# A change to a kernel

A Trainium2 kernel in raw Bass. Each change is traced through the code before it is run; then its result is given, and at the end why.

## The inputs

From the reference program:

~~~python
D_MODEL = 1024
BATCH = 1
SEQ = 256
DEPTH = 2
GRID_W = 64
CTX_LEN = 256
N_EVEN = (DEPTH + 1) // 2
N_ODD = DEPTH // 2
MLA_HEADS = 8
QK_NOPE_DIM = 64
QK_ROPE_DIM = 32
QK_HEAD_DIM = QK_NOPE_DIM + QK_ROPE_DIM
V_HEAD_DIM = 64
Q_LORA_RANK = 384
KV_LORA_RANK = 256
QK_SCALE = QK_HEAD_DIM ** -0.5
ROPE_BASE = 10000.0
BLOCK_Q = 128
CONV_GROUPS = 8
CONV_GROUP_DIM = 64
CONV_DIM = CONV_GROUPS * CONV_GROUP_DIM
CONV_WIDTH = 3
CONV_OFFSET = Q_LORA_RANK + KV_LORA_RANK + QK_ROPE_DIM
IN_PROJ_DIM = CONV_OFFSET + 3 * CONV_DIM
MIX_OUT_DIM = MLA_HEADS * V_HEAD_DIM + CONV_DIM
FOURIER_GROUPS = 4
FOURIER_GROUP_DIM = D_MODEL // FOURIER_GROUPS
D_FF = ((8 * D_MODEL + 3 * 256 - 1) // (3 * 256)) * 256
EPS = 1e-6
POOL_WINDOWS = (2, 4, 8, 16)
POOL_GROUP = 64
POOL_WIDTH = POOL_GROUP * len(POOL_WINDOWS)
ATTN_HEADS = 4
ATTN_HEAD_DIM = 64
ATTN_WIDTH = ATTN_HEADS * ATTN_HEAD_DIM
IDX_HEADS = 8
IDX_DIM = 64
TOPK_MAX = 256
Q_BLOCK = 128
HGRN_HEADS = 4
HGRN_EXPAND = 128
def setup_inputs(seed=0):
    out = dict(first_inputs(seed))
    for name, value in second_inputs(seed + 1).items():
        if name != "x":
            out[name + "_2"] = value
    return out
def setup_inputs(seed=0):
    import zlib
    import numpy as np
    out = dict(_drawn_inputs(seed))
    spreads = {}
    factors = {'ctx': 3.344,
     'norm2_g': 3.248,
     'q_norm_g': 8.0,
     'kv_norm_g': 8.0,
     'q_gain': 8.0,
     'k_gain': 8.0,
     'b_ada_2': 4.918,
     'pool_scale_2': 8.0,
     'hgrn_lb_2': 8.0,
     'hgrn_norm_g_2': 28.252,
     'rel_bias_2': 2.987}
    for name, (base, spread) in spreads.items():
        noise = np.random.default_rng([zlib.crc32(name.encode()), seed]).standard_normal(out[name].shape)
        drawn = base * np.exp(spread * noise) if base else spread * noise
        out[name] = __import__('jax').numpy.asarray(drawn.astype(out[name].dtype))
    for name, factor in factors.items():
        out[name] = (out[name] * factor).astype(out[name].dtype)
    return out
~~~

## The kernel

This version passes the check below. Parts that the changes do not touch are left out, as marked.

~~~python
from contextlib import ExitStack
import numpy as np
import concourse.bass as bass
from concourse import mybir
ALU = mybir.AluOpType
ACT = mybir.ActivationFunctionType
F32 = mybir.dt.float32
AX = mybir.AxisListType.X
P = 128
T = 256
D = 1024
KD = D // P
# ... lines 13 to 25 left out
BUCKETS, MAX_DIST = 32, 128
# ... lines 27 to 34 left out
RAW = 4
MODC = 3 * D
ADA_N = MODC // P
FIRST_GATE = 2 * D // P
FIRST_N = FIRST_GATE // 2
BY_PE = (1, 3, 5, 7)
# ... lines 41 to 53 left out
CHUNKS = KF // 2 - RAW // 2
FINAL_BY_ACT = 6
PAIRS = [2, 2, 2, 2, 2, 1]
HALF = 3 * P
HIDDEN_SUMS = 4 + 4 * CHUNKS
SLOTS = 3
SLOT = 4096
NBANK = 3
# ... lines 62 to 66 left out
VC, NVEC = {}, 0
for _name, _n in (("norm_g", 32), ("q_norm", 3), ("kv_norm", 2), ("q_gain", 2), ("conv", 12), ("ln_g", 48),
                  ("ln_b", 48), ("pool_scale", 4), ("lb", 8), ("hgrn_norm", 8)):
    VC[_name] = NVEC
# ... lines 71 to 74 left out
        self.name, self.src, self.nb, self.cols, self.first = name, src, nb, cols, first
        self.unit0, self.per = unit0, per
def build(nc, I, out, stop=10, dbg=None):
    subs = SUBS[:stop]
    with ExitStack() as ctx:
        def sb(name, shape):
            return ctx.enter_context(nc.sbuf_tensor(name, shape, F32))
        def sem(name):
            return ctx.enter_context(nc.semaphore(name))
        ring = [sb(f"ring{i}", [P, SLOT]) for i in range(SLOTS)]
        ada_ring = [sb(f"ada_ring{i}", [P, D]) for i in range(ADA_SLOTS)]
        crow = sb("crow", [P, 2, D])
        sums = sb("sums", [P, 3, 24])
        sums_ctx = sb("sums_ctx", [P, 16])
        x = sb("x", [P, KD, T])
        xc = sb("xc", [P, KD, T])
        sq = sb("sq", [P, KD, T])
# ... lines 92 to 97 left out
        yab = sb("yab", [P, 4, T])
        sil = sb("sil", [P, 2, T])
# ... lines 100 to 102 left out
        cols = sb("cols", [P, 3, KD])
        csil = sb("csil", [P, 3, KD])
        ada_b = sb("ada_b", [P, 10, 24])
        mod = sb("mod", [P, 24])
        modc = sb("modc", [P, 16])
        vec = sb("vec", [P, NVEC])
        small = sb("small", [P, 64])
        lbv = sb("lbv", [P, 8, HH])
        ones = sb("ones", [P, P])
# ... lines 112 to 116 left out
        work = sb("work", [P, 2, T])
        top8 = sb("top8", [P, 16])
        raw_cols = sb("raw_cols", [P, 16])
        lin = [ctx.enter_context(nc.psum_tensor(f"lin{i}", [P, 512], F32)) for i in range(NBANK)]
        pstat = ctx.enter_context(nc.psum_tensor("pstat", [P, 512], F32))
        pa = [ctx.enter_context(nc.psum_tensor(f"small_ps{i}", [P, 512], F32)) for i in range(4)]
        keys_second = [pstat, pstat, pa[0], pa[1]]
        bias_rows = nc.dram_tensor("bias_rows", [AH, P * 512 + 512], F32, kind="Internal").ap()
        s_weights = [sem(f"weights_in_slot{i}") for i in range(SLOTS)]
        s_ada_dma = [sem(f"ada_weights_in_slot{i}") for i in range(ADA_SLOTS)]
        s_ada_used = sem("ada_blocks_used")
        s_crow_dma = sem("crow_dma")
        s_silu_rows = sem("silu_rows")
        s_unit = sem("units_summed")
        s_taken_by_act, s_taken_by_dve = sem("units_taken_by_act"), sem("units_taken_by_dve")
        s_act_chain = sem("act_chain")
        s_ada_first_dma = [sem(f"first_ada_weights_in_slot{i}") for i in range(FIRST_N)]
# ... lines 134 to 153 left out
        s_dve_chain = sem("dve_chain")
# ... lines 155 to 210 left out
        s_silu_out_gate = sem("silu_out_gate")
        s_squares = sem("squares")
# ... lines 213 to 218 stand in the diff
        s_folded = sem("folded")
        s_raw_scaled = sem("raw_scaled")
# ... lines 221 to 264 left out
        def nth(eng, s, times=1):
            key = (str(eng.engine), s.num)
            followed[key] = followed.get(key, 0) + times * (16 if s.num in by_dma else 1)
            return followed[key]
# ... lines 269 to 272 left out
        def phase(s, name, src, nb, width, units, taker):
            first = phases[-1].first + phases[-1].nb if phases else 0
# ... lines 275 to 314 left out
        by_name = {ph.name: ph for ph in phases}
# ... lines 316 to 414 left out
        def hidden_place(pair):
            return ([yab[:, 0:2], yab[:, 2:4], att[:, 6:8]] + [xc[:, 2 * n:2 * n + 2] for n in range(4)]
                    + [rec[:, 10 + 2 * n:12 + 2 * n] for n in range(3)] + [sil[:, 0:2]])[pair].rearrange("p a b -> p (a b)")
# ... lines 418 to 422 left out
        def first_weights(n):
            place = (big[:, 0:8], big[:, 8:16], big[:, 16:24], proj[:, 0:8], proj[:, 8:16], proj[:, 16:24],
                     h[:], rec[:, 0:8])[n]
            return place.rearrange("p a b -> p (a b)")
# ... lines 427 to 443 stand in the diff
                        sp.dma_start(dst, src).then_inc(s_tables_dma, 16)
                if n == 3:
                    sp.dma_start(x[:], I["x"]).then_inc(s_x_dma, 16)
            def load(ph, i, j):
                n, slot = ph.first + j, (ph.first + j) % SLOTS
                if not isinstance(i, int):
# ... lines 450 to 455 stand in the diff
                for j in range(min(SLOTS, ph.nb)):
                    load(ph, 0, j)
                if ph.name == (0, "in_a"):
                    sp.dma_start(rec[:, 8:16], I["ctx"]).then_inc(s_ctx_dma, 16)
                    sp.dma_start(crow[:, 1], I["crow"][:, 1]).then_inc(s_crow2_dma, 16)
                if whole > 1:
                    with sp.Fori(1, whole) as i:
                        for j in range(SLOTS):
                            load(ph, i, j)
                for b in range(whole * SLOTS, ph.nb):
                    load(ph, b // SLOTS, b % SLOTS)
                if ph.name == (0, "in_b"):
                    for dst, src in ((masks[:], I["masks"]), (causal[:], I["causal"]), (poolw[:], I["poolw"])):
                        sp.dma_start(dst, src).then_inc(s_mixer_tables_dma, 16)
                if ph.name == (0, "wo"):
                    sp.wait_ge(s_rope_tables_used, nth(sp, s_rope_tables_used))
                    sp.wait_ge(s_bias_rows_dma, nth(sp, s_bias_rows_dma, AH))
                    for a in range(AH):
                        for tt in range(TT):
                            at = 255 - P * tt
                            src = bias_rows[a, at:at + P * 511].rearrange("(p s) -> p s", s=511)[:, 0:T]
                            sp.dma_start(bias[:, a, tt, :], src).then_inc(s_bias_dma, 16)
            for k in range(0, KD, 2):
                if k < FINAL_BY_ACT:
                    sp.wait_ge(s_x_new, k + 2)
                else:
                    sp.wait_ge(s_final_tiles, KD - FINAL_BY_ACT)
                sp.dma_start(out[:, k:k + 2], x[:, k:k + 2]).then_inc(s_result_dma, 16)
            sp.wait_ge(s_result_dma, nth(sp, s_result_dma, KD // 2))
        @block.gpsimd
        def _(pool):
            pool.memset(ones[:], 1.0).then_inc(s_fills, 1)
            pool.memset(eps[:, 0:1], 1e-6).then_inc(s_fills, 1)
            pool.memset(eps[:, 1:2], 1e-5).then_inc(s_fills, 1)
            pool.wait_ge(s_ada_first_dma[FIRST_N - 1], 16)
            ada_issued = [0]
            def ada_issue(used):
                while ada_issued[0] < min(used + ADA_SLOTS, ADA_N * len(subs) - FIRST_GATE):
# ... lines 494 to 497 left out
                    pool.dma_start(ada_ring[n % ADA_SLOTS][:], I["ada"][n]).then_inc(s_ada_dma[n % ADA_SLOTS], 16)
            def combine(ph, f, j):
                n, done = ph.first + RAW // 2 + j, f * CHUNKS + j
                if j:
                    pool.wait_ge(s_fourth_product, done - 1)
                    pool.wait_ge(s_sixth_product, done)
# ... lines 504 to 507 left out
                pool.wait_ge(s_weights[n % SLOTS], (n // SLOTS + 1) * 16)
# ... lines 509 to 513 left out
            def combine_result(s, f, b):
# ... lines 515 to 523 left out
                pool.wait_ge(s_weights[n % SLOTS], (n // SLOTS + 1) * 16)
# ... lines 525 to 529 left out
            for s, kind in enumerate(subs):
                if kind == "ffn":
# ... lines 532 to 535 left out
                    for j in range(1 if centred_late(s) else 0, CHUNKS):
                        combine(by_name[s, "w13"], f, j)
# ... lines 538 to 541 left out
        def _(act):
            A = nc.scalar.activation
            def take(u, pairs):
                act.wait_ge(s_unit, (u) + 1)
                for dst, lo, hi, p0, p1 in pairs:
                    src = lin[u % NBANK][p0:p1, lo:hi]
                    if len(dst.shape) == 3:
                        src = src.rearrange("p (a b) -> p a b", a=dst.shape[1])
                    ins = A(dst, src, ACT.Copy)
# ... lines 551 to 559 stand in the diff
                    act.wait_ge(s_bias_row_summed, nth(act, s_bias_row_summed))
                    rows = tok[:].rearrange("p a b -> p (a b)")[:, a * 512:(a + 1) * 512]
                    A(rows, pa[a][:], ACT.Copy).then_inc(s_bias_row_taken, 1)
# ... lines 563 to 568 left out
            def deviation(e=0):
                act.wait_ge(s_sums_over_features, nth(act, s_sums_over_features))
                A(sd[:], pstat[:, 0:T], ACT.Sqrt, scale=1.0 / D, bias=eps[:, e:e + 1]).then_inc(s_deviation, 1)
            def squares(dst, src, last_unit=None):
                for k in range(0, KD, 2):
                    if last_unit is not None:
                        act.wait_ge(*taken(last_unit - (KD - 1) + k + 1))
                    A(dst[:, k:k + 2], src[:, k:k + 2], ACT.Square).then_inc(s_squares, 1)
            def col(name, n=0):
                return vec[:, VC[name] + n:VC[name] + n + 1]
            def fold_in(s, before):
# ... lines 580 to 582 left out
                if s < len(subs):
                    for k in range(KD):
                        act.wait_ge(*taken(before - (KD - 1) + k))
                        A(fold[:, k, 0:T], x[:, k], ACT.Copy, scale=fold_gain[:, k:k + 1]).then_inc(s_folded, 1)
                        if not centred and k % 2:
                            A(sq[:, k - 1:k + 1], x[:, k - 1:k + 1], ACT.Square).then_inc(s_fold_squares, 1)
                if centred:
                    for k in range(0, KD, 2):
                        act.wait_ge(s_x_centred, nth(act, s_x_centred))
                        A(sq[:, k:k + 2], xc[:, k:k + 2], ACT.Square).then_inc(s_fold_squares, 1)
# ... lines 593 to 599 left out
            def mla(s):
                u = unit0[s, "in_a"]
                def latent(u, parts, squared):
                    act.wait_ge(s_unit, u + 1)
                    for dst, lo, hi, gain in parts:
                        src = lin[u % NBANK][:, lo:hi]
                        if len(dst.shape) == 3:
                            src = src.rearrange("p (a b) -> p a b", a=dst.shape[1])
# ... lines 608 to 645 left out
                for n in range(4):
                    un, tt, half = unit0[s, "uq"] + n, n // 2, n % 2
# ... lines 648 to 706 left out
            def mix(s):
# ... lines 708 to 751 left out
                A(proj[:, HQ:HQ + 4], proj[:, HQ:HQ + 4], ACT.Silu).then_inc(s_silu_q, 1)
# ... lines 753 to 758 left out
                A(sq[:, 4:6], pa[0][:].rearrange("p (a b) -> p a b", a=2), ACT.Copy).then_inc(s_far_scores, 1)
# ... lines 760 to 784 left out
                A(proj[:, HG:HG + 4], proj[:, HG:HG + 4], ACT.Silu).then_inc(s_silu_out_gate, 1)
# ... lines 786 to 816 left out
                    A(big[:, 2 * m:2 * m + 2], lin[(ug + m) % NBANK][:].rearrange("p (a b) -> p a b", a=2),
                      ACT.Sigmoid).then_inc(s_taken_by_act, 1)
# ... lines 819 to 830 stand in the diff
                        act.wait_ge(s_first_rows, nth(act, s_first_rows))
                        A(first_rows(i), lin[i][0:2], ACT.Copy).then_inc(s_first_rows_taken, 1)
                if not folded(s) and not spectral(s):
                    act.wait_ge(s_modulation_ready, nth(act, s_modulation_ready))
                    for k in range(KD):
                        shift, scale = mod[:, k:k + 1], mod[:, 8 + k:9 + k]
                        if s < FIRST2:
                            act.wait_ge(s_x_scaled, nth(act, s_x_scaled))
                            A(h[:, k], xc[:, k], ACT.Identity, bias=shift).then_inc(s_h_ready, 1)
# ... lines 840 to 842 left out
                if kind == "mla":
                    act.wait_ge(s_ctx_dma, nth(act, s_ctx_dma))
                    squares(sq, rec[:, 8:16])
# ... lines 846 to 852 left out
                    A(crow[:, 1], crow[:, 1], ACT.Silu).then_inc(s_silu_rows, 1)
                    mla(s)
                if kind == "ffn":
                    u0 = unit0[s, "w13"]
                    f = ffn_before(s)
                    for n in range(RAW):
                        if n >= 2:
                            act.wait_ge(*taken(u0 + n - 2))
                        if folded(s) and n < RAW:
                            act.wait_ge(s_raw_scaled, nth(act, s_raw_scaled))
                            A(sil[:, n % 2], raw_pair(n)[:, 0], ACT.Silu, bias=raw_shift(n, 0)).then_inc(s_silu, 1)
# ... lines 864 to 869 left out
                        else:
                            act.wait_ge(s_unit, (u0 + n) + 1)
                            A(sil[:, n % 2], lin[(u0 + n) % NBANK][:, 0:T], ACT.Silu).then_inc(s_silu, 1)
                    for j in range(CHUNKS + 1):
# ... lines 874 to 878 left out
                        if j:
                            act.wait_ge(s_second_gate, nth(act, s_second_gate))
                            A(second_gate, second_gate, ACT.Silu).then_inc(s_second_gate_silu, 1)
                            act.wait_ge(s_hidden_turned, nth(act, s_hidden_turned))
                            at = RAW + 2 * (j - 1)
                            A(big[:, at:at + 2], pstat[:].rearrange("p (a b) -> p a b", a=2), ACT.Copy).then_inc(s_hidden_kept, 1)
                        if j < CHUNKS:
                            act.wait_ge(s_first_gate, nth(act, s_first_gate))
                            A(first_gate, first_gate, ACT.Silu).then_inc(s_first_gate_silu, 1)
# ... lines 888 to 890 left out
                if kind == "fourier":
                    u = unit0[s, "dft"]
                    for n in range(8):
                        if n == 5:
                            act.wait_ge(s_sums_over_features, nth(act, s_sums_over_features))
                            A(token_deviation, pstat[:, 0:TT], ACT.Sqrt, scale=1.0 / D, bias=eps[:, 0:1]).then_inc(s_deviation, 1)
# ... lines 897 to 922 left out
        def _(dve):
# ... lines 924 to 974 left out
            def combine_result_twice(s, b):
                ph, i = result_block(s, b)
                slot, made = (ph.first + i) % SLOTS, ffn_before(s) * (CHUNKS + len(PAIRS)) + CHUNKS + b
# ... lines 978 to 1059 left out
            def keep_modulation(s):
                dve.wait_ge(s_ada_used, ADA_N * (s + 1) - FIRST_GATE)
# ... lines 1062 to 1077 stand in the diff
                    ps = lin[2][:, c:16:2].rearrange("p (n m) -> p n m", m=2)
                    total = total.rearrange("p (n m) -> p n m", m=2)[:, BY_PE[0]:8:2]
# ... lines 1080 to 1082 left out
            def fold_gains(s):
# ... lines 1084 to 1086 left out
                shift, scale = ada_b[:, s, 0:8], ada_b[:, s, 8:16]
                g = VC["norm_g"] + 8 * s if s < FIRST2 else VC["ln_g"] + 8 * (s - FIRST2 - 1)
                V.scalar_tensor_tensor(fold_gain, scale, 1.0, vec[:, g:g + 8], ALU.add, ALU.mult).then_inc(s_dve_chain, 1)
                if s < FIRST2:
                    V.tensor_copy(fold_shift, shift).then_inc(s_dve_chain, 1)
                else:
                    b = VC["ln_b"] + 8 * (s - FIRST2 - 1)
                    V.tensor_scalar(next_gain, vec[:, g:g + 8], ALPHA, None, ALU.mult)
                    V.tensor_scalar(next_shift, vec[:, b:b + 8], ALPHA, None, ALU.mult)
                    V.scalar_tensor_tensor(fold_shift, scale, 1.0, vec[:, b:b + 8], ALU.add, ALU.mult).then_inc(s_dve_chain, 1)
# ... lines 1097 to 1102 left out
            def fold_statistics(s):
                if s > FIRST2:
                    dve.wait_ge(s_mean_sums, nth(dve, s_mean_sums))
                    if s < len(subs):
                        V.tensor_scalar(minus_mean, pa[2][:, 0:T], -1.0 / D, None, ALU.mult).then_inc(s_dve_chain, 1)
# ... lines 1108 to 1114 left out
                V.tensor_tensor(sq[:, 0:4], sq[:, 0:4], sq[:, 4:8], ALU.add).then_inc(s_dve_chain, 1)
                dve.wait_ge(s_dve_chain, nth(dve, s_dve_chain))
                V.tensor_tensor(sq[:, 0:2], sq[:, 0:2], sq[:, 2:4], ALU.add).then_inc(s_squares_added, 1)
# ... lines 1118 to 1121 left out
            def scale_token_table(s):
# ... lines 1123 to 1126 left out
                dve.wait_ge(s_weights[ph.first % SLOTS], (ph.first // SLOTS + 1) * 16)
# ... lines 1128 to 1130 left out
            def scaled_tiles(s):
                for k in range(KD):
                    V.tensor_tensor(xc[:, k], (xc if s > FIRST2 else x)[:, k], rstd[:], ALU.mult).then_inc(s_x_scaled, 1)
# ... lines 1134 to 1157 left out
            def modulation(s):
                if folded(s) or spectral(s):
                    V.tensor_copy(mod[:, 16:24], ada_b[:, s, 16:24]).then_inc(s_dve_chain, 1)
# ... lines 1161 to 1164 left out
                        dve.wait_ge(s_dve_chain, nth(dve, s_dve_chain))
                    return
# ... lines 1167 to 1182 stand in the diff
                    V.tensor_scalar(gate, gate, 1.0, 0.5 if subs[s] == "ffn" else 1.0, ALU.add, ALU.mult).then_inc(s_dve_chain, 1)
# ... lines 1184 to 1189 stand in the diff
                dve.wait_ge(s_rstd_made, nth(dve, s_rstd_made))
            def prepare_residual(s):
# ... lines 1192 to 1196 left out
            final_sum, final_squares = yab[:, 0], yab[:, 1]
            def final_first_tiles():
                dve.wait_ge(s_mean_sums, nth(dve, s_mean_sums))
                for k in range(0, KD - 2, 2):
                    V.scalar_tensor_tensor(xc[:, k:k + 2], pa[2][:, 0:T].unsqueeze(1).broadcast_to([P, 2, T]), -1.0 / most,
                                           x[:, k:k + 2], ALU.mult, ALU.add).then_inc(s_x_centred, 1)
                V.scalar_tensor_tensor(xc[:, KD - 2], pa[2][:, 0:T], -1.0 / most, x[:, KD - 2],
# ... lines 1204 to 1210 left out
                V.tensor_tensor(final_squares, sq[:, 0], sq[:, KD - 2], ALU.add).then_inc(s_dve_chain, 1)
                dve.wait_ge(s_dve_chain, nth(dve, s_dve_chain))
            def final_last_tile(u):
# ... lines 1214 to 1217 left out
                V.tensor_tensor(final_sum, final_sum, xc[:, KD - 1], ALU.add).then_inc(s_final_parts, 1)
                dve.wait_ge(s_fold_squares, nth(dve, s_fold_squares))
                V.tensor_tensor(final_squares, final_squares, sq[:, KD - 1], ALU.add).then_inc(s_final_parts, 1)
            def final_norm():
                mean = sq[:, 3].unsqueeze(1).broadcast_to([P, 2, T])
                dve.wait_ge(s_final_mean, 1)
                V.tensor_scalar(sq[:, 3], pstat[:, 0:T], -1.0 / D, None, ALU.mult).then_inc(s_final_mean_taken, 1)
                dve.wait_ge(s_final_mean_taken, 1)
                for k in range(0, KD, 2):
                    V.tensor_tensor(xc[:, k:k + 2], xc[:, k:k + 2], mean, ALU.add).then_inc(s_x_centred, 1)
# ... lines 1228 to 1234 left out
                for k in range(KD):
                    V.tensor_tensor(xc[:, k], xc[:, k], rstd[:], ALU.mult).then_inc(s_x_scaled, 1)
                dve.wait_ge(s_x_scaled, tiles_scaled(len(subs)) + KD)
                for k in range(FINAL_BY_ACT, KD):
                    g, b = VC["ln_g"] + 8 * (len(subs) - 1 - FIRST2) + k, VC["ln_b"] + 8 * (len(subs) - 1 - FIRST2) + k
                    V.tensor_scalar(x[:, k], xc[:, k], vec[:, g:g + 1], vec[:, b:b + 1], ALU.mult, ALU.add).then_inc(s_final_tiles, 1)
# ... lines 1241 to 1263 left out
            def mla(s):
# ... lines 1265 to 1289 left out
                for n in range(4):
                    tt, half = n // 2, n % 2
# ... lines 1292 to 1386 left out
            def mix(s):
# ... lines 1388 to 1415 left out
                def largest(rounds):
                    for r in rounds:
                        for tt in range(TT):
                            src = sil[:, tt] if r == 0 else work[:, tt]
# ... lines 1420 to 1475 left out
                for n in range(LEVEL_STEPS):
# ... lines 1477 to 1487 left out
                    else:
                        V.tensor_tensor(q_l, q, xc[:, 4:8], ALU.mult)
                        V.tensor_tensor(k_l, key, xc[:, 0:4], ALU.mult).then_inc(s_level_ready, 1)
# ... lines 1491 to 1495 left out
                for tt in range(TT):
# ... lines 1497 to 1504 left out
                    V.tensor_tensor(lg, lg, sil[:, tt].unsqueeze(1).broadcast_to([P, AH, T]), ALU.add).then_inc(s_dve_chain, 1)
# ... lines 1506 to 1526 left out
                for m in range(KD):
# ... lines 1528 to 1539 left out
                    dve.wait_ge(s_dve_chain, nth(dve, s_dve_chain))
                    ins = V.tensor_tensor(h[:, m], att[:, 0], att[:, 2], ALU.add)
# ... lines 1542 to 1548 stand in the diff
                                    gain_rows[:, 64 * w:64 * w + 64].unsqueeze(1).broadcast_to([P, TT, 64]), ALU.mult)
                V.memset(qk_gain, 1.0).then_inc(s_dve_chain, 1)
                dve.wait_ge(s_dve_chain, nth(dve, s_dve_chain))
                V.tensor_tensor(qk_gain[0:NOPE], vec[0:NOPE, VC["q_gain"]:VC["q_gain"] + 1],
                                vec[0:NOPE, VC["q_gain"] + 1:VC["q_gain"] + 2], ALU.mult).then_inc(s_dve_chain, 1)
                dve.wait_ge(s_dve_chain, nth(dve, s_dve_chain))
                lb = [vec[:, VC["lb"] + HH * l:VC["lb"] + HH * l + HH] for l in range(DEPTH)]
                V.tensor_tensor(lbv[:, 0], lb[0], lb[1], ALU.max).then_inc(s_dve_chain, 1)
                dve.wait_ge(s_dve_chain, nth(dve, s_dve_chain))
                V.tensor_tensor(lbv[:, 1], lb[0], lbv[:, 0], ALU.subtract).then_inc(s_dve_chain, 1)
                dve.wait_ge(s_dve_chain, nth(dve, s_dve_chain))
                V.tensor_tensor(lbv[:, 2], lb[1], lbv[:, 0], ALU.subtract).then_inc(s_dve_chain, 1)
                dve.wait_ge(s_dve_chain, nth(dve, s_dve_chain))
                V.tensor_copy(lbv[:, 3], lbv[:, 0]).then_inc(s_bound_logits, 1)
            def bounds_finished():
# ... lines 1564 to 1575 left out
                dve.wait_ge(s_dve_chain, nth(dve, s_dve_chain))
                V.tensor_scalar(lbv[:, 6:8], lbv[:, 6:8], -1.0, 1.0, ALU.mult, ALU.add).then_inc(s_dve_chain, 1)
# ... lines 1578 to 1586 stand in the diff
                    first_sums()
                    modulation(0)
                    dve.wait_ge(s_x_dma, nth(dve, s_x_dma))
                elif folded(s) or spectral(s):
                    fold_statistics(s)
                elif s < FIRST2:
# ... lines 1593 to 1600 left out
                elif s < FIRST2 and not spectral(s):
                    for k in range(KD):
                        V.scalar_tensor_tensor(xc[:, k], x[:, k], mod[:, 8 + k:9 + k], rstd[:], ALU.mult, ALU.mult)\
                         .then_inc(s_x_scaled, 1)
                elif not spectral(s):
                    dve.wait_ge(s_h_ready, tiles_of_h_before(s + 1))
# ... lines 1607 to 1612 stand in the diff
                        V.scalar_tensor_tensor(rec[:, 8 + k], rec[:, 8 + k], modc[:, 8 + k:9 + k], yab[:, 0],
                                               ALU.mult, ALU.mult).then_inc(s_x_scaled, 1)
# ... lines 1615 to 1617 left out
                if kind == "fourier":
                    ada(ADA_IN_FOURIER)
                    u = unit0[s, "dft"] + 8
                    for n in range(4):
# ... lines 1622 to 1634 left out
                        first = h[:, 2 * n:2 * n + 2, 0:1]
                        V.tensor_tensor(first, first, pa[2][:, 2 * n:2 * n + 2].unsqueeze(2), ALU.add).then_inc(s_taken_by_dve, 1)
# ... lines 1637 to 1678 left out
        def _(pe):
            mm = nc.tensor.matmul
            def slot_of(ph, i, j):
                n = ph.first + j
                pe.wait_ge(s_weights[n % SLOTS], (i + (n // SLOTS + 1)) * 16)
                return ring[n % SLOTS]
            def bank(u, i=0, per=0):
                if isinstance(i, int):
                    u, i = u + i * per, 0
                    if u >= NBANK:
                        pe.wait_ge(*taken(u - NBANK))
                    return lin[u % NBANK]
                s, n = taken(u - NBANK)
                pe.wait_ge(s, i * per + n)
                return lin[u % NBANK]
            def tile_sum(dst, w, at, nk, rhs, m=P, step=None):
                for k in range(nk):
                    lo = at + k * (step or m)
                    ins = mm(dst, w[:, lo:lo + m], rhs(k), start=k == 0, stop=k == nk - 1)
                return ins
# ... lines 1699 to 1702 left out
            def squares_summed():
                for k in range(KD):
                    if k % 2 == 0:
                        pe.wait_ge(s_squares, nth(pe, s_squares))
                    ins = mm(pstat[:, 0:T], ones[:], sq[:, k], start=k == 0, stop=k == KD - 1)
                ins.then_inc(s_sums_over_features, 1)
# ... lines 1709 to 1714 left out
            def folded_squares_summed():
# ... lines 1716 to 1718 left out
                ins.then_inc(s_sums_over_features, 1)
            def token_squares_summed():
# ... lines 1721 to 1724 left out
                ins.then_inc(s_sums_over_features, 1)
            def mean_summed():
                pe.wait_ge(s_tiles_added, nth(pe, s_tiles_added, KD - 1))
                mm(pa[2][:, 0:T], ones[:], rstd[:], start=True, stop=True).then_inc(s_mean_sums, 1)
# ... lines 1729 to 1755 left out
                    tiles_merged[0] += 1
                return h[:, k]
# ... lines 1758 to 1765 stand in the diff
                        ins.then_inc(s_first_rows, 1)
            def first_turned():
                for i in range(len(BY_PE)):
# ... lines 1769 to 1775 left out
            def project(s, name, rhs):
                ph = by_name[s, name]
                nk = ph.cols // (ph.per * P)
                for i, j in blocks(pe, ph):
                    w = slot_of(ph, i, j)
                    for c in range(ph.per):
                        b = bank(ph.unit0 + j * ph.per + c, i, SLOTS * ph.per)
                        tile_sum(b[:, 0:T], w, c * nk * P, nk, rhs).then_inc(s_unit, 1)
# ... lines 1784 to 1840 left out
            def results(s):
# ... lines 1842 to 1855 left out
                for b, pairs in enumerate(PAIRS):
                    last = b == len(PAIRS) - 1
# ... lines 1858 to 1892 left out
                ph = by_name[s, "w2d"]
                for m in (6, 7):
                    w = slot_of(ph, 0, m - 6)
                    pe.wait_ge(s_result_added, 7 * f + (2, 7)[m - 6])
                    for k in range(KF):
                        if m == 6 and k in (8, 14, 20):
                            turn_results((k - 8) // 6)
                        if s + 1 == len(subs) and m == KD - 1 and k == KF // 2:
                            pe.wait_ge(s_tiles_added, nth(pe, s_tiles_added, KD - 2))
                            mm(pa[2][:, 0:T], ones[:], rstd[:], start=True, stop=True).then_inc(s_mean_sums, 1)
                        ins = mm(lin[(u + m) % NBANK][:, 0:T], w[:, k * P:(k + 1) * P], big[:, k], start=k == 0, stop=k == KF - 1)
                    ins.then_inc(s_unit, 1)
                pe.wait_ge(*taken(u + 5))
            def mla(s):
# ... lines 1907 to 1917 stand in the diff
                tile_sum(b[:, 0:T], w, 3 * KD * P, KD, lat)
                tile_sum(b[:, T:2 * T], w, 3 * KD * P, KD, con).then_inc(s_unit, 1)
                w = slot_of(by_name[s, "in_b"], 0, 0)
                b = bank(u + 3)
                keys, ropes = b, bank(u + 4)
                for n in range(2 * KD):
                    k = n % KD
                    ins = mm(keys[:, n // KD * T:n // KD * T + T], w[:, k * P:(k + 1) * P], (lat, con)[n // KD](k),
# ... lines 1926 to 1928 left out
                    for j, k in ((2 * n // KD, 2 * n % KD), (2 * n // KD, 2 * n % KD + 1)):
                        ins = mm(ropes[:, j * ROPE:(j + 1) * ROPE], (lat, con)[j // 2](k)[:, j % 2 * P:j % 2 * P + P],
# ... lines 1931 to 1936 left out
                for n in range(4):
                    tt, half = n // 2, n % 2
# ... lines 1939 to 2087 left out
            def mix(s):
# ... lines 2089 to 2228 left out
                for n in range(2):
                    mm(pa[2 + n][:], ones[:], rec[:, 4 + 2 * n:6 + 2 * n].rearrange(
# ... lines 2231 to 2235 left out
                ph = by_name[s, "branch"]
                for m in range(KD):
# ... lines 2238 to 2240 left out
                    b = bank(ph.unit0 + 2 * m)
                    tile_sum(b[:, 0:T], w, at, 2, lambda k: yab[:, k])
# ... lines 2243 to 2250 stand in the diff
                       start=True, stop=True).then_inc(s_bias_row_summed, 1)
# ... lines 2252 to 2261 stand in the diff
                    pe.wait_ge(s_bias_row_taken, nth(pe, s_bias_row_taken, AH))
                elif s < FIRST2 and not folded(s) and not spectral(s):
                    squares_summed()
# ... lines 2265 to 2270 left out
                if kind == "ffn":
                    ph = by_name[s, "w13"]
# ... lines 2273 to 2283 left out
            for n, done in enumerate((s_final_mean, s_final_squares)):
                pe.wait_ge(s_final_parts, n + 1)
                mm((pstat, pa[3])[n][:, 0:T], ones[:], yab[:, n], start=True, stop=True).then_inc(done, 1)
# ... lines 2287 to 2292 left out
    for half, pos in enumerate((t // 64, t % 64)):
# ... lines 2294 to 2303 left out
    S, U = i[:, None], i[None, :]
# ... lines 2305 to 2342 left out
def layout(v):
# ... lines 2344 to 2361 left out
    norm_g = np.stack([v["norm1_g"], v["norm2_g"]], 1)
# ... lines 2363 to 2370 left out
    at = QL + KVL
# ... lines 2372 to 2407 left out
def kernel(**inputs):
# ... lines 2409 to 2412 left out
    I = {k: nc.dram_tensor(f"in_{k}", a.shape, mybir.dt.from_np(a.dtype), kind="ExternalInput").ap()
# ... lines 2414 to 2419 left out
~~~

## The check

Each version is built for the chip and then run in the instruction-level simulator with its race detector on. The run must end, and the outputs must be finite and agree with the reference within bounds. A version can fail by a data race, a semaphore race, a deadlock, NaN or inf, wrong values, a read of memory that it has not written, or a refusal by the build. The simulator fills memory that was never written with NaN and refuses most reads of bytes that still belong to an earlier tile.

## Change 1, to the kernel above

~~~diff
--- before.py
+++ after.py
@@ -213,6 +213,10 @@
         s_sums_over_features = sem("sums_over_features")
         s_tables_dma = sem("tables_dma")
         s_bucket_tables_dma = sem("bucket_tables_dma")
+        s_row_spread = sem("condition_row_spread")
+        s_ada_first_half_dma = [sem(f"first_half_of_last_first_ada_weights{i}") for i in range(2)]
+        s_first_latents_dma = sem("first_latents_weights_dma")
+        s_first_squares_added = sem("first_squares_added")
         s_tiles_added = sem("tiles_added")
         s_fold_ready = sem("fold_ready")
         s_fold_squares = sem("fold_squares")
@@ -427,17 +431,27 @@
         def first_rows(i):
             return bias[0:2, 2 + i].rearrange("p a b -> p (a b)")
         ctx_row = att[:, 0:4].rearrange("p a b -> p (a b)")
+        condition_rows = [yab[0:1].rearrange("p a b -> p (a b)"), xc[0:1, 4:8].rearrange("p a b -> p (a b)")]
         block = ctx.enter_context(nc.Block())
         @block.sync
         def _(sp):
-            for dst, src in ((sil[0:BUCKETS], I["onehot"]), (work[0:BUCKETS], I["relb"])):
-                sp.dma_start(dst, src).then_inc(s_bucket_tables_dma, 16)
+            sp.dma_start(condition_rows[0], I["crow"][0:1, 0]).then_inc(s_crow_dma, 16)
+            sp.dma_start(condition_rows[1], I["crow_ctx"][0:1]).then_inc(s_crow_dma, 16)
             sp.dma_start(cols[:], I["cols"]).then_inc(s_cols_dma, 16)
-            sp.dma_start(crow[:, 0], I["crow"][:, 0]).then_inc(s_crow_dma, 16)
-            sp.dma_start(ctx_row, I["crow_ctx"]).then_inc(s_crow_dma, 16)
+            def first_half(n, half):
+                src = I["ada_pe"][BY_PE.index(n)] if n in BY_PE else I["ada_first"][n]
+                done = s_ada_first_dma[n] if half else s_ada_first_half_dma[n - FIRST_N]
+                sp.dma_start(first_weights(n)[:, half * D:half * D + D], src[:, half * D:half * D + D]).then_inc(done, 16)
             for n in range(FIRST_N):
                 src = I["ada_pe"][BY_PE.index(n)] if n in BY_PE else I["ada_first"][n]
-                sp.dma_start(first_weights(n), src).then_inc(s_ada_first_dma[n], 16)
+                if n < FIRST_N - 2:
+                    sp.dma_start(first_weights(n), src).then_inc(s_ada_first_dma[n], 16)
+                else:
+                    for last in (FIRST_N - 2, FIRST_N - 1):
+                        first_half(last, n + 2 - FIRST_N)
+                if n == 1:
+                    for dst, src in ((sil[0:BUCKETS], I["onehot"]), (work[0:BUCKETS], I["relb"])):
+                        sp.dma_start(dst, src).then_inc(s_bucket_tables_dma, 16)
                 if n == 2:
                     for dst, src in ((vec[:], I["vec"]), (ada_b[:], I["ada_b"]), (ident[:], I["ident"]),
                                      (rope_rows, I["rope_rows"]), (gain_rows, I["gain_rows"])):
@@ -450,6 +464,11 @@
                     sp.wait_ge(s_unit, i * SLOTS * ph.per + (ph.unit0 + (j + 1 - SLOTS) * ph.per))
                 elif i * SLOTS + n >= SLOTS:
                     sp.wait_ge(s_unit, unit_end[i * SLOTS + n - SLOTS])
+                if ph.name == (0, "in_a"):
+                    sp.dma_start(ring[slot][:, 0:ph.cols // 2], ph.src[0][:, 0:ph.cols // 2]).then_inc(s_first_latents_dma, 16)
+                    sp.dma_start(ring[slot][:, ph.cols // 2:ph.cols], ph.src[0][:, ph.cols // 2:ph.cols])\
+                      .then_inc(s_weights[slot], 16)
+                    return
                 sp.dma_start(ring[slot][:, 0:ph.cols], ph.src[i * SLOTS + j]).then_inc(s_weights[slot], 16)
             for ph in phases:
                 whole = ph.nb // SLOTS if ph.nb >= 3 * SLOTS else 1
@@ -551,9 +570,10 @@
                 ins.then_inc(s_taken_by_act, 1)
             act.wait_ge(s_cols_dma, nth(act, s_cols_dma))
             A(csil[:], cols[:], ACT.Silu).then_inc(s_silu_c, 1)
-            act.wait_ge(s_crow_dma, nth(act, s_crow_dma, 2))
-            A(crow[:, 0], crow[:, 0], ACT.Silu)
-            A(ctx_row, ctx_row, ACT.Silu).then_inc(s_silu_rows, 1)
+            for i, row in enumerate((crow[:, 0], ctx_row)):
+                for half in range(2):
+                    act.wait_ge(s_row_spread, nth(act, s_row_spread))
+                    A(row[:, half * 512:half * 512 + 512], pa[2 * i + half][:], ACT.Silu).then_inc(s_silu_rows, 1)
             act.wait_ge(s_fills, nth(act, s_fills, 3))
             def bias_rows_out():
                 for a in range(AH):
@@ -819,12 +839,13 @@
             for s, kind in enumerate(subs):
                 before = unit0[s, FIRST_PHASE[kind]] - 1
                 if s == 0:
-                    bias_rows_out()
                     act.wait_ge(s_x_dma, nth(act, s_x_dma))
                 if folded(s) or spectral(s):
                     fold_in(s, before)
                 elif s < FIRST2:
                     squares(sq, x, before if s else None)
+                    if s == 0:
+                        bias_rows_out()
                     deviation()
                 if kind == "mla":
                     for i in range(2):
@@ -1062,16 +1083,32 @@
                 V.tensor_tensor(ada_b[:, s], sums[:, s % 3], ada_b[:, s], ALU.add).then_inc(s_modulation_kept, 1)
                 dve.wait_ge(s_modulation_kept, nth(dve, s_modulation_kept))
             def first_products(groups):
+                def by_row(n, m):
+                    w = first_weights(n).rearrange("p (m k) -> p m k", m=2)
+                    V.tensor_tensor_reduce(xc[:, 0:4].rearrange("p a b -> p (a b)"), w[:, m], crow[:, 0], 1.0, 0.0,
+                                           ALU.mult, ALU.add, sums[:, 0, 2 * n + m:2 * n + m + 1]).then_inc(s_dve_chain, 1)
+                    dve.wait_ge(s_dve_chain, nth(dve, s_dve_chain))
+                def by_context_row(n, m):
+                    w = first_weights(n).rearrange("p (m k) -> p m k", m=2)
+                    V.tensor_tensor_reduce(w[:, m], w[:, m], ctx_row, 1.0, 0.0, ALU.mult, ALU.add,
+                                           sums_ctx[:, 2 * n + m:2 * n + m + 1]).then_inc(s_dve_chain, 1)
+                    dve.wait_ge(s_dve_chain, nth(dve, s_dve_chain))
                 for n in groups:
-                    dve.wait_ge(s_ada_first_dma[n], 16)
-                    w = first_weights(n).rearrange("p (m k) -> p m k", m=2)
-                    for m in range(2):
-                        at = 2 * n + m
-                        V.tensor_tensor_reduce(xc[:, 0:4].rearrange("p a b -> p (a b)"), w[:, m], crow[:, 0], 1.0, 0.0,
-                                               ALU.mult, ALU.add, sums[:, 0, at:at + 1])
-                        V.tensor_tensor_reduce(w[:, m], w[:, m], ctx_row, 1.0, 0.0, ALU.mult, ALU.add,
-                                               sums_ctx[:, at:at + 1]).then_inc(s_dve_chain, 1)
-                        dve.wait_ge(s_dve_chain, nth(dve, s_dve_chain))
+                    if n >= FIRST_N - 2:
+                        dve.wait_ge(s_ada_first_half_dma[n - FIRST_N], 16)
+                        by_row(n, 0)
+                        by_context_row(n, 0)
+                        dve.wait_ge(s_ada_first_dma[n], 16)
+                        by_row(n, 1)
+                        by_context_row(n, 1)
+                    else:
+                        dve.wait_ge(s_ada_first_dma[n], 16)
+                        by_row(n, 0)
+                        by_row(n, 1)
+                        if n == 0:
+                            dve.wait_ge(s_silu_rows, nth(dve, s_silu_rows, 2))
+                        by_context_row(n, 0)
+                        by_context_row(n, 1)
             def first_sums():
                 dve.wait_ge(s_first_turned, nth(dve, s_first_turned))
                 for c, total in enumerate((sums[:, 0, 0:16], sums_ctx[:])):
@@ -1167,16 +1204,12 @@
                 if s:
                     V.tensor_copy(mod[:], ada_b[:, s]).then_inc(s_dve_chain, 1)
                 else:
+                    dve.wait_ge(s_tables_dma, nth(dve, s_tables_dma, 5))
                     V.tensor_tensor(mod[:, 0:16], sums[:, 0, 0:16], ada_b[:, 0, 0:16], ALU.add).then_inc(s_dve_chain, 1)
                 dve.wait_ge(s_dve_chain, nth(dve, s_dve_chain))
                 scale, gate = mod[:, 8:16], mod[:, 16:24]
                 if s < FIRST2:
                     g = vec[:, VC["norm_g"] + 8 * s:VC["norm_g"] + 8 * s + 8]
-                    if s == 0:
-                        V.tensor_tensor(modc[:], sums_ctx[:], ada_b[:, 0, 0:16], ALU.add).then_inc(s_dve_chain, 1)
-                        dve.wait_ge(s_dve_chain, nth(dve, s_dve_chain))
-                        V.scalar_tensor_tensor(modc[:, 8:16], modc[:, 8:16], 1.0, g, ALU.add, ALU.mult).then_inc(s_dve_chain, 1)
-                        dve.wait_ge(s_dve_chain, nth(dve, s_dve_chain))
                     V.scalar_tensor_tensor(scale, scale, 1.0, g, ALU.add, ALU.mult).then_inc(s_modulation_ready, 1)
                     dve.wait_ge(s_modulation_ready, nth(dve, s_modulation_ready))
                 else:
@@ -1184,6 +1217,12 @@
                     dve.wait_ge(s_dve_chain, nth(dve, s_dve_chain))
                     V.tensor_scalar(scale, scale, 1.0, None, ALU.add).then_inc(s_modulation_ready, 1)
                     dve.wait_ge(s_modulation_ready, nth(dve, s_modulation_ready))
+            def context_modulation():
+                g = vec[:, VC["norm_g"]:VC["norm_g"] + 8]
+                V.tensor_tensor(modc[:], sums_ctx[:], ada_b[:, 0, 0:16], ALU.add).then_inc(s_dve_chain, 1)
+                dve.wait_ge(s_dve_chain, nth(dve, s_dve_chain))
+                V.scalar_tensor_tensor(modc[:, 8:16], modc[:, 8:16], 1.0, g, ALU.add, ALU.mult).then_inc(s_dve_chain, 1)
+                dve.wait_ge(s_dve_chain, nth(dve, s_dve_chain))
             def make_rstd(dst):
                 dve.wait_ge(s_deviation, nth(dve, s_deviation))
                 V.reciprocal(dst, sd[:]).then_inc(s_rstd_made, 1)
@@ -1542,7 +1581,6 @@
                     ins.then_inc(s_branches_merged, 1)
                     dve.wait_ge(s_branches_merged, nth(dve, s_branches_merged))
             def tables_and_bounds():
-                dve.wait_ge(s_tables_dma, nth(dve, s_tables_dma, 5))
                 for w in range(2):
                     V.tensor_tensor(rope_tab[:, w].rearrange("p t c d -> p t (c d)"),
                                     rope_rows.rearrange("p (t n) -> p t n", t=TT),
@@ -1578,9 +1616,12 @@
                 dve.wait_ge(s_dve_chain, nth(dve, s_dve_chain))
             for s, kind in enumerate(subs):
                 if s == 0:
-                    dve.wait_ge(s_silu_rows, nth(dve, s_silu_rows))
+                    dve.wait_ge(s_silu_rows, nth(dve, s_silu_rows, 2))
                     first_products(BY_DVE[0:2])
-                    tables_and_bounds()
+                    dve.wait_ge(s_squares, nth(dve, s_squares, KD // 2))
+                    V.tensor_tensor(sq[:, 0:4], sq[:, 0:4], sq[:, 4:8], ALU.add).then_inc(s_dve_chain, 1)
+                    dve.wait_ge(s_dve_chain, nth(dve, s_dve_chain))
+                    V.tensor_tensor(sq[:, 0:2], sq[:, 0:2], sq[:, 2:4], ALU.add).then_inc(s_first_squares_added, 1)
                     first_products(BY_DVE[2:3])
                     make_rstd(rstd[:])
                     first_products(BY_DVE[3:4])
@@ -1607,6 +1648,8 @@
                     V.tensor_scalar(x[:], x[:], ALPHA, None, ALU.mult).then_inc(s_dve_chain, 1)
                     dve.wait_ge(s_dve_chain, nth(dve, s_dve_chain))
                 if kind == "mla":
+                    tables_and_bounds()
+                    context_modulation()
                     ada(ADA_BEFORE_CONTEXT)
                     make_rstd(yab[:, 0])
                     for k in range(KD):
@@ -1758,8 +1801,11 @@
             def first_modulation(groups):
                 for n in groups:
                     i = BY_PE.index(n)
-                    pe.wait_ge(s_ada_first_dma[n], 16)
                     for k in range(KD):
+                        if k == 0 and n >= FIRST_N - 2:
+                            pe.wait_ge(s_ada_first_half_dma[n - FIRST_N], 16)
+                        elif k in (0, KD // 2):
+                            pe.wait_ge(s_ada_first_dma[n], 16)
                         ins = mm(lin[i // 2][0:2, i % 2 * T:i % 2 * T + T], csil[:, 0:2, k],
                                  first_weights(n)[:, k * T:(k + 1) * T], start=k == 0, stop=k == KD - 1)
                     if i % 2:
@@ -1907,11 +1953,13 @@
                 hc = rec[:, 0:8]
                 u = unit0[s, "in_a"]
                 lat, con = h_tile, (lambda k: hc[:, k])
+                first = ring[by_name[s, "in_a"].first % SLOTS]
+                pe.wait_ge(s_first_latents_dma, 16)
+                b = bank(u)
+                tile_sum(b[:, 0:T], first, 0, KD, lat)
+                squares_summed()
+                tile_sum(b[:, T:2 * T], first, KD * P, KD, lat).then_inc(s_unit, 1)
                 w = slot_of(by_name[s, "in_a"], 0, 0)
-                b = bank(u)
-                tile_sum(b[:, 0:T], w, 0, KD, lat)
-                squares_summed()
-                tile_sum(b[:, T:2 * T], w, KD * P, KD, lat).then_inc(s_unit, 1)
                 tile_sum(bank(u + 1)[:, 0:T], w, 2 * KD * P, KD, lat).then_inc(s_unit, 1)
                 pe.wait_ge(s_context_ready, nth(pe, s_context_ready))
                 b = bank(u + 2)
@@ -2243,8 +2291,15 @@
                     tile_sum(b[:, T:2 * T], w, at + 2 * P, 2, lambda k: yab[:, 2 + k]).then_inc(s_unit, 1)
                     b = bank(ph.unit0 + 2 * m + 1)
                     tile_sum(b[:, 0:T], w, at + 4 * P, 4, lambda k: rec[:, k]).then_inc(s_unit, 1)
+            def condition_spread():
+                pe.wait_ge(s_crow_dma, nth(pe, s_crow_dma, 2))
+                for i in range(2):
+                    for half in range(2):
+                        mm(pa[2 * i + half][:], ones[0:1], condition_rows[i][:, half * 512:half * 512 + 512],
+                           start=True, stop=True).then_inc(s_row_spread, 1)
             def bias_rows_made():
                 pe.wait_ge(s_bucket_tables_dma, nth(pe, s_bucket_tables_dma, 2))
+                pe.wait_ge(s_silu_rows, nth(pe, s_silu_rows, 4))
                 for a in range(AH):
                     rb = work[0:BUCKETS].rearrange("p a b -> p (a b)")[:, a * P:(a + 1) * P]
                     mm(pa[a][:], rb, sil[0:BUCKETS].rearrange("p a b -> p (a b)"),
@@ -2252,10 +2307,15 @@
             pe.wait_ge(s_fills, nth(pe, s_fills, 3))
             for s, kind in enumerate(subs):
                 if s == 0:
-                    bias_rows_made()
+                    condition_spread()
                     pe.wait_ge(s_silu_c, nth(pe, s_silu_c))
                     first_modulation(BY_PE[0:2])
-                    squares_summed()
+                    bias_rows_made()
+                    pe.wait_ge(s_first_squares_added, 1)
+                    nth(pe, s_squares, KD // 2)
+                    for k in range(2):
+                        ins = mm(pstat[:, 0:T], ones[:], sq[:, k], start=k == 0, stop=k == 1)
+                    ins.then_inc(s_sums_over_features, 1)
                     first_modulation(BY_PE[2:4])
                     pe.wait_ge(s_tables_dma, nth(pe, s_tables_dma, 5))
                     first_turned()
~~~

### Trace

1. The diff in order.
   - New semaphores: s_row_spread, two s_ada_first_half_dma, s_first_latents_dma, s_first_squares_added.
   - SP: condition rows go to yab[0:1] and xc[0:1, 4:8]; weight blocks 6 and 7 arrive in halves; onehot and relb move after block 1; in_a is loaded in two halves.
   - ACT: four Silu reads of pa[0..3] fill crow[:, 0] and ctx_row; bias_rows_out moves after squares.
   - DVE: first_products is split; the table wait moves into modulation; the context part becomes context_modulation; sq is folded before the sum; tables_and_bounds moves into the mla branch.
   - PE: condition_spread, half waits, a two-tile first sum, an early in_a wait.

2. Constants: FIRST_GATE = 2*1024//128 = 16, so FIRST_N = 8. The index `n - FIRST_N` gives -2 for n=6 and -1 for n=7, which are entries 0 and 1 of a two-entry list. At loop n=6, `first_half(last, n + 2 - FIRST_N)` has half 0 for blocks 6 and 7; at n=7 it has half 1. Each of the four DMAs has its own semaphore, so 16 means a full landing, as the Trainium skill's DMA page requires of a wait. Each block arrives exactly once.

3. Do the readers wait for the right half? On PE block 7 has k=0 waiting on the first half and k=4 on `s_ada_first_dma[n]`. Column 4*256 = 1024 = D starts the second half, and k=3 ends at 1024. For n=1, k=0 and k=4 wait on the same full DMA. If DVE takes the even blocks, block 6 waits for half 0, handles m=0 (columns 0 to 1023), then waits for half 1 and handles m=1. The in-place product touches only the half already landed. Pool still waits on s_ada_first_dma[7], now the second half only, but the printed DMA behind it writes ada_ring, not block 7.

4. Condition spread. SP puts two [1,1024] rows in place, giving s_crow_dma 32; PE waits `nth(pe, s_crow_dma, 2)` = 32. PE has already waited s_fills 3, so ones is written. The operands are ones[0:1] ([1,128]) and a [1,512] row piece; the output is 512 fp32 = 2048 bytes, one bank. For (i, half) the banks are pa[0], pa[1], pa[2], pa[3], matching ACT's `pa[2 * i + half]`. ACT waits 1, 2, 3, 4 in turn. start=True and stop=True on every matmul means nothing stale is added. Every partition receives row 0; the products sum w over its free axis against crow, which is consistent with a row equal on all partitions, and so is taking row 0 of the input.

5. Do the new staging rows collide? DVE's product scratch is xc[:, 0:4], disjoint from xc[0:1, 4:8]. The first full xc write is the s_x_scaled loop, and yab[:, 0] is first overwritten by `make_rstd(yab[:, 0])`. Both follow DVE's wait for s_silu_rows 4, which follows all four PE reads. The placement of rope_rows and gain_rows is in lines left out, so their overlap cannot be checked here.

6. s_silu_rows counts. DVE waits 2 before block 0, enough for crow[:, 0], whose halves are the first two increments. In block 0 the next wait, `nth(dve, s_silu_rows, 2)`, is 4 and precedes the first ctx_row read. The later crow[:, 1] Silu is increment 5; a later nth by DVE would give 5. PE waits 4 before bias_rows_made reuses pa, which closes the overwrite of unread banks.

7. Could moving bias_rows_out close a cycle? ACT: four row Silus, x wait, four squares, bias rows, deviation. PE: spread, modulation 1 and 3, bias rows, wait s_first_squares_added, sum, modulation 5 and 7. DVE: two blocks, wait s_squares 4, add, next block, make_rstd. The squares need only x. DVE's add needs the squares and rows. PE's bias matmuls need the rows and bucket tables. ACT's bias copies need those matmuls, and deviation needs the sum. Each arrow points to something earlier on its engine, so these lines have no cycle.

8. The folded squares. sq[:, 0:4] += sq[:, 4:8], chain wait, sq[:, 0:2] += sq[:, 2:4], then PE sums tiles 0 and 1 with start at k=0 and stop at k=1. All eight tiles are covered. The first add is waited for, as the Trainium skill's Vector page demands of a same-engine read after write. `nth(pe, s_squares, KD // 2)` records 4 without waiting, so the context squares are waited for at 5 to 8. Can ACT overwrite sq with context squares too soon? ACT first passes deviation's s_sums_over_features wait, which follows PE's reads and, through s_first_squares_added, DVE's.

9. Tables. The wait for 80 now stands before the first printed use of ada_b and vec in modulation(0); first_sums' printed lines use lin[2] and sums. tables_and_bounds runs later on DVE, past that wait. Does ACT need s_bound_logits early? ACT's printed line after deviation goes straight to s_first_rows, so DVE can reach the mla branch through first_sums. The bound-logits wait itself is left out.

10. context_modulation waits on each of its writes before `modc[:, 8 + k:9 + k]` is read. modc[:, 0:8] can reach ACT through the context s_x_scaled increments that come after. s_modulation_ready still rises once, after scale. The removed modc block carried only chain waits, and they move with it.

11. in_a: the block is 4*KD*P = 4096 columns, and half is 2048. PE's first two tiles cover 0 to 1023 and 1024 to 2047 under s_first_latents_dma 16. `slot_of` then waits s_weights 16 before column 2048. PE's printed uses of in_a all come from block 0, consistent with one block and one increment each. The slot's reuse is still held by s_unit.

12. Five semaphores are added; the total in use is not printable from these lines. bias_rows_out writes tok later than before, still ahead of ACT's own mla work.

13. Forecast: the riskiest new access is the reuse of pa[0..3] by bias rows after the spread, closed by `pe.wait_ge(s_silu_rows, nth(pe, s_silu_rows, 4))`. What remains open is the unseen place of rope_rows across the move. No printed line leads to a failure, so a pass is expected.

Verdict before the run: it passes the check (chance of passing: 80 in 100).

### Result

The version passed the check. It also gave the right result on a Trainium2 chip.

## Why change 1 passed

A near version failed with a data race:

~~~text
RaceCondition: Single-core race (core 0)
WRITE(xc) without proper synchronization with prior op WRITE(xc) which is DVE instruction #1, but this WRITE is only synchronized with DVE instructions through #0.
Prior Instruction I-2967 : DVE TENSOR_TENSOR_REDUCE wait:S[first_ada_weights_in_slot0]>=16 out=[dt.float32@xc_set:[[2048, 128], [1, 1024]], dt.float32@sums_set:[[72, 128], [1, 1]]] in=[dt.float32@big_set:[[6144, 128], [1, 1024]], dt.float32@crow_set:[[2048, 128], [1, 1024]], 0, 1] isa_opcode=174 verify=True op_name=TENSOR_TENSOR_REDUCE rd1_en=True subdim=0 shape=CustomDveShape.TTSS imm2=0.0 row=1 perf_max=0 stateful=False 
[cut]
~~~

From that version to this one:

~~~diff
--- before.py
+++ after.py
@@ -1087,5 +1087,6 @@
                     w = first_weights(n).rearrange("p (m k) -> p m k", m=2)
                     V.tensor_tensor_reduce(xc[:, 0:4].rearrange("p a b -> p (a b)"), w[:, m], crow[:, 0], 1.0, 0.0,
-                                           ALU.mult, ALU.add, sums[:, 0, 2 * n + m:2 * n + m + 1])
+                                           ALU.mult, ALU.add, sums[:, 0, 2 * n + m:2 * n + m + 1]).then_inc(s_dve_chain, 1)
+                    dve.wait_ge(s_dve_chain, nth(dve, s_dve_chain))
                 def by_context_row(n, m):
                     w = first_weights(n).rearrange("p (m k) -> p m k", m=2)
~~~

The change regroups the products. Before it, each row product into the scratch `xc[:, 0:4]` was followed by a context product that carried `.then_inc(s_dve_chain, 1)` and a wait, so the next scratch write came after that wait. The new ordinary branch calls `by_row(n, 0)` and then `by_row(n, 1)`, so two writes of the same scratch become neighbours on the Vector engine.

This version keeps them ordered inside `by_row`, by `.then_inc(s_dve_chain, 1)` followed by `dve.wait_ge(s_dve_chain, nth(dve, s_dve_chain))`. The near version lacked both there.

Its message shows WRITE(xc) after WRITE(xc). The prior is I-2967, a TENSOR_TENSOR_REDUCE that waits on first_ada_weights_in_slot0 and writes 1024 columns of xc, which fits `by_row(0, 0)`. It is DVE instruction #1, while the later write is synchronised only through #0. The later write is not named; likely it is `by_row(0, 1)`.

The rule comes from the message: queue order on the Vector engine does not count as ordering two writes of the same bytes. The scratch products are not read in the printed lines, so harm on a chip from the near version is unproven and not run.

The other new hazard, reuse of `pa`, is closed by `pe.wait_ge(s_silu_rows, nth(pe, s_silu_rows, 4))`.

The trace in hindsight. The pass was reached without the deciding check: step 5 set the scratch `xc[:, 0:4]` only against the staging row `xc[0:1, 4:8]`, and no step asked whether consecutive `by_row` calls overwrite it in order. Step 13 named the `pa` reuse as riskiest; that access is closed as it said, but the near version broke at the scratch.

Steps 4, 6, 7 and 8 close the spread, the silu counts, the cycle and the folded squares from printed lines. Steps 5 and 9 left the place of rope_rows and the bound-logits wait open, and step 4 only inferred equal rows in the input; the passing result settles these for this check.

To carry over. When a regrouping puts two Vector instructions that write the same scratch next to each other, check that a semaphore wait still stands between them, even if the scratch values are not used.
